# A change to a kernel

A Trainium2 kernel in Tile. Each change is traced through the code before it is run; then its result is given, and at the end why.

## The inputs

From the reference program:

~~~python
D_MODEL = 1024
BATCH = 1
SEQ = 2048
DEPTH = 1
ATT_HEADS = 8
ATT_KV_HEADS = 2
ATT_HEAD_DIM = 128
ATT_GROUP = ATT_HEADS // ATT_KV_HEADS
ROPE_THETA = 500000.0
ROPE_FRACTION = 4
IDX_HEADS = 4
IDX_DIM = 64
TOPK_MAX = 256
Q_BLOCK = 128
SSM_EXPAND = 2
SSM_D_INNER = SSM_EXPAND * D_MODEL
SSM_HEAD_DIM = 64
SSM_HEADS = SSM_D_INNER // SSM_HEAD_DIM
SSM_GROUPS = 4
SSM_STATE = 128
SSM_CONV = 4
SSM_CHUNK = 128
N_BRANCHES = 2
EPS = 1e-6
ATT_Q_DIM = ATT_HEADS * ATT_HEAD_DIM
ATT_KV_DIM = ATT_KV_HEADS * ATT_HEAD_DIM
ATT_ROT_DIM = ATT_HEAD_DIM // ROPE_FRACTION
IDX_ROT_DIM = IDX_DIM // ROPE_FRACTION
SSM_CONV_DIM = SSM_D_INNER + 2 * SSM_GROUPS * SSM_STATE
IN_SPLITS = (ATT_Q_DIM, ATT_KV_DIM, ATT_KV_DIM, ATT_Q_DIM, IDX_HEADS * IDX_DIM, IDX_DIM, IDX_HEADS,
             SSM_D_INNER, SSM_CONV_DIM, SSM_HEADS, N_BRANCHES * D_MODEL)
IN_DIM = sum(IN_SPLITS)
kernel_name = "hybrid_dsa_mamba2_gated_block"
_drawn_inputs = setup_inputs
def setup_inputs(seed: int = 0) -> dict:
    key = jax.random.key(seed)
    ks = jax.random.split(key, 24)
    nrm = jax.random.normal
    f32 = jnp.float32
    dt0 = jnp.exp(jax.random.uniform(ks[14], (DEPTH, SSM_HEADS), dtype=f32)
                  * (np.log(0.1) - np.log(0.001)) + np.log(0.001))
    return {
        "x": nrm(ks[0], (BATCH, SEQ, D_MODEL), f32),
        "c": nrm(ks[1], (BATCH, D_MODEL), f32),
        "positions": jnp.broadcast_to(jnp.arange(SEQ, dtype=jnp.int32)[None, :], (BATCH, SEQ)),
        "ada_w": nrm(ks[2], (DEPTH, D_MODEL, 3 * D_MODEL), f32) * (0.5 * D_MODEL ** -0.5),
        "ada_b": nrm(ks[3], (DEPTH, 3 * D_MODEL), f32) * 0.01,
        "norm_g": 1.0 + 0.1 * nrm(ks[4], (DEPTH, D_MODEL), f32),
        "w_in": nrm(ks[5], (DEPTH, D_MODEL, IN_DIM), f32) * D_MODEL ** -0.5,
        "q_norm_g": 1.0 + 0.1 * nrm(ks[6], (DEPTH, ATT_HEAD_DIM), f32),
        "k_norm_g": 1.0 + 0.1 * nrm(ks[7], (DEPTH, ATT_HEAD_DIM), f32),
        "idx_k_ln_g": 1.0 + 0.1 * nrm(ks[8], (DEPTH, IDX_DIM), f32),
        "idx_k_ln_b": 0.01 * nrm(ks[9], (DEPTH, IDX_DIM), f32),
        "conv_w": nrm(ks[10], (DEPTH, SSM_CONV, SSM_CONV_DIM), f32) * SSM_CONV ** -0.5,
        "conv_b": 0.01 * nrm(ks[11], (DEPTH, SSM_CONV_DIM), f32),
        "dt_bias": dt0 + jnp.log(-jnp.expm1(-dt0)),
        "a_log": jnp.log(jax.random.uniform(ks[12], (DEPTH, SSM_HEADS), f32, 1.0, 16.0)),
        "d_skip": 1.0 + 0.1 * nrm(ks[13], (DEPTH, SSM_HEADS), f32),
        "ssm_norm_g": 1.0 + 0.1 * nrm(ks[15], (DEPTH, SSM_D_INNER), f32),
        "w_branch_att": nrm(ks[16], (DEPTH, ATT_Q_DIM, D_MODEL), f32) * ATT_Q_DIM ** -0.5,
        "w_branch_ssm": nrm(ks[17], (DEPTH, SSM_D_INNER, D_MODEL), f32) * SSM_D_INNER ** -0.5,
        "w_out": nrm(ks[18], (DEPTH, D_MODEL, D_MODEL), f32) * D_MODEL ** -0.5,
    }
def setup_inputs(seed=0):
    import zlib
    import numpy as np
    out = dict(_drawn_inputs(seed))
    spreads = {}
    factors = {'ada_b': 8.0,
     'q_norm_g': 8.0,
     'k_norm_g': 8.0,
     'idx_k_ln_g': 8.0,
     'idx_k_ln_b': 42.59,
     'conv_b': 8.0,
     'd_skip': 5.792,
     'ssm_norm_g': 3.251}
    for name, (base, spread) in spreads.items():
        noise = np.random.default_rng([zlib.crc32(name.encode()), seed]).standard_normal(out[name].shape)
        drawn = base * np.exp(spread * noise) if base else spread * noise
        out[name] = jnp.asarray(drawn.astype(out[name].dtype))
    for name, factor in factors.items():
        out[name] = (out[name] * factor).astype(out[name].dtype)
    return out
~~~

## The kernel

This version passes the check below. Parts that the changes do not touch are left out, as marked.

~~~python
import math
from contextlib import ExitStack
import numpy as _np
import concourse.bass as bass
import concourse.tile as tile
from concourse import mybir
import concourse._compat as _compat
def _warn_once_fixed(msg, *args, **kwargs):
    pass
_compat.warn_once_per_call_stack = _warn_once_fixed
_compat.log.warn_once_per_call_stack = _warn_once_fixed
try:
# ... lines 13 to 19 left out
U8 = mybir.dt.uint8
I8 = mybir.dt.int8
AF = mybir.ActivationFunctionType
OP = mybir.AluOpType
AX = mybir.AxisListType
PSUM = bass.MemoryType.PSUM
DRAM = bass.MemoryType.DRAM
P = 128
D = 1024
KC = D // P
HD = 128
# ... lines 31 to 35 left out
SH = 32
SG = 4
SP = 64
EPS = 1e-6
# ... lines 40 to 42 left out
C_Q, C_K, C_V, C_ZA = 0, 1024, 1280, 1536
C_QI, C_DT, C_G = 2560, 8004, 8036
C_ZS, C_X, C_B, C_C = 2884, 4932, 6980, 7492
def inv_freq(rot):
    return _np.power(_np.float32(THETA), -(_np.arange(0, rot, 2, dtype=_np.float32) / _np.float32(rot))).astype(_np.float32)
class Layer:
    def __init__(self, ctx, tc, a, out):
        self.ctx, self.tc, self.nc, self.a, self.out = ctx, tc, tc.nc, a, out
        self.S = a["x"].shape[1]
        self.HT = self.S // 2
        self.NT = self.S // P
        self.topk = min(256, self.S // 4)
        self.dram = ctx.enter_context(tc.tile_pool(name="scratch", bufs=1, space=DRAM))
        self.const = ctx.enter_context(tc.tile_pool(name="const", bufs=1))
        self.bg, self.credit, self.done, self.ps = [], 0.0, set(), {}
    def pump(self, us):
        self.credit = min(self.credit + us, 40.0)
        while self.credit > 0 and self.bg:
            try:
                r = next(self.bg[0])
                if r == 0:
                    break
                self.credit -= r
            except StopIteration:
                self.bg.pop(0)
    def drain(self):
        while self.bg:
            try:
                if next(self.bg[0]) == 0:
                    raise RuntimeError("background work waits for what never comes")
            except StopIteration:
                self.bg.pop(0)
    def banks(self, ctx, name, side="left", **bufs):
# ... lines 76 to 78 left out
    def bank(self, tag):
        pool, n = self.ps[tag]
        return pool.tile([P, 512], F32, name=tag, tag=tag, bufs=n)
    def mm3(self, ps, sh, sl, mh, ml, start, stop):
        t = self.nc.tensor
        t.matmul(ps, sh, mh, start=start, stop=False)
        t.matmul(ps, sl, mh, start=False, stop=False)
        t.matmul(ps, sh, ml, start=False, stop=stop)
    def rsqrt(self, pool, v, n, eps=EPS, scale=1.0):
        nc = self.nc
        w = pool.tile([P, n], F32, name="rs_w", tag="rs_w", bufs=2)
        i = pool.tile([P, n], I32, name="rs_i", tag="rs_i", bufs=2)
        y = pool.tile([P, n], F32, name="rs_y", tag="rs_y", bufs=3)
        s = pool.tile([P, n], F32, name="rs_s", tag="rs_s", bufs=2)
        nc.vector.tensor_scalar(w, v, scale, eps, op0=OP.mult, op1=OP.add)
        nc.vector.tensor_scalar(i, w.bitcast(I32), 1, None, op0=OP.logical_shift_right)
        nc.vector.tensor_scalar(y.bitcast(I32), i, -1.0, 1597463007.0, op0=OP.mult, op1=OP.add)
        for _ in range(3):
            nc.vector.tensor_tensor(s, y, y, op=OP.mult)
            nc.vector.scalar_tensor_tensor(s, s, -0.5, w, op0=OP.mult, op1=OP.mult)
            nc.vector.scalar_tensor_tensor(y, s, 1.5, y, op0=OP.add, op1=OP.mult)
        return y
    def consts(self):
        nc, a, c = self.nc, self.a, self.const
        self.ident = c.tile([P, P], F32, name="ident")
        nc.gpsimd.memset(self.ident, 0.0)
        nc.gpsimd.affine_select(self.ident, self.ident, pattern=[[-1, P]], compare_op=OP.not_equal,
                                fill=1.0, base=0, channel_multiplier=1)
        self.ones = c.tile([P, P], F32, name="ones")
        nc.gpsimd.memset(self.ones, 1.0)
# ... lines 109 to 121 left out
        cp = tmp.enter_context(self.tc.tile_pool(name="cols", bufs=1))
        va = cp.tile([P, P], F32, name="va")
        vb = cp.tile([P, P], F32, name="vb")
        nc.vector.memset(va, 0.0)
        nc.vector.memset(vb, 0.0)
        nc.sync.dma_start(va[0:8], a["c"].rearrange("b (k p) -> (b k) p", p=P))
        nc.sync.dma_start(va[8:16], a["norm_g"].rearrange("b (k p) -> (b k) p", p=P))
        nc.sync.dma_start(va[16:32], a["ada_b"][:, 0:2 * D].rearrange("b (k p) -> (b k) p", p=P))
        pos_i = cp.tile([self.NT, P], I32, name="pos_i")
        nc.sync.dma_start(pos_i, a["positions"].rearrange("b (t p) -> (b t) p", p=P))
        nc.vector.tensor_copy(va[32:32 + self.NT], pos_i)
# ... lines 133 to 138 stand in the diff
        self.ca = c.tile([P, P], F32, name="ca")
        self.cb = c.tile([P, P], F32, name="cb")
        nc.vector.tensor_copy(self.ca, pt[:, 0:P])
        nc.vector.tensor_copy(self.cb, pt[:, P:2 * P])
        tmp.close()
        self.sc = c.tile([P, KC], F32, name="sc")
        nc.scalar.activation(self.sc, self.ca[:, 0:8], AF.Silu)
# ... lines 146 to 153 left out
        self.dtb = bcast("dtb", a["dt_bias"], SH)
        self.neg_a = bcast("neg_a", a["a_log"], SH)
        self.dsk = bcast("dsk", a["d_skip"], SH)
    def rope_tables(self):
        nc, c, NT = self.nc, self.const, self.NT
        nf = ROPE_HALF + IDX_HALF
        with self.tc.tile_pool(name="rope", bufs=1) as p:
            inv = p.tile([P, nf], F32, name="inv")
            for i, v in enumerate(list(inv_freq(2 * ROPE_HALF)) + list(inv_freq(2 * IDX_HALF))):
                nc.gpsimd.memset(inv[:, i:i + 1], float(v))
            ang = p.tile([P, NT, nf], F32, name="ang")
            for t in range(NT):
                nc.vector.tensor_scalar(ang[:, t], inv, self.ca[:, 32 + t:33 + t], None, op0=OP.mult)
            two_pi = 2 * math.pi
            c1 = 6.28125
            c2 = float(_np.float32(_np.round((two_pi - c1) * 2 ** 18) / 2 ** 18))
            c3 = float(_np.float32(two_pi - c1 - c2))
            self.cos = c.tile([P, NT, nf], F32, name="cos")
            self.sin = c.tile([P, NT, nf], F32, name="sin")
            for tab, turn in ((self.sin, 0.0), (self.cos, 0.25)):
                n = p.tile([P, NT, nf], F32, name="n")
                r = p.tile([P, NT, nf], F32, name="r")
                ni = p.tile([P, NT, nf], I32, name="ni")
                nc.vector.tensor_scalar(n, ang, 1.0 / two_pi, turn, op0=OP.mult, op1=OP.add)
                nc.vector.tensor_copy(ni, n)
                nc.vector.tensor_copy(n, ni)
                nc.vector.scalar_tensor_tensor(r, n, -c1, ang, op0=OP.mult, op1=OP.add)
                nc.vector.scalar_tensor_tensor(r, n, -c2, r, op0=OP.mult, op1=OP.add)
                nc.vector.scalar_tensor_tensor(r, n, -c3, r, op0=OP.mult, op1=OP.add)
                if turn:
                    nc.vector.tensor_scalar(r, r, two_pi * turn, None, op0=OP.add)
                m = p.tile([P, NT, nf], F32, name="m")
                nc.vector.tensor_scalar(m, r, math.pi, -two_pi, op0=OP.is_gt, op1=OP.mult)
                nc.vector.tensor_tensor(r, r, m, op=OP.add)
                nc.vector.tensor_scalar(m, r, -math.pi, two_pi, op0=OP.is_lt, op1=OP.mult)
# ... lines 189 to 261 stand in the diff
        lo = self.wpool.tile([P, 512], F32R, name="w_lo", tag="w_lo", bufs=self.wb)
        nc.scalar.copy(hi[:, :cols], raw[:, :cols])
        self.w_eng.tensor_tensor(lo[:, :cols], raw[:, :cols], hi[:, :cols].bitcast(F32), op=OP.subtract)
        return hi, lo
    def w_tok(self, segs):
        cols = sum(n for _, n in segs)
        res = []
        for k in range(KC):
            raw = self.wpool.tile([P, 512], F32, name="w_raw", tag="w_raw", bufs=3)
            o = 0
            for c0, n in segs:
                self.nc.sync.dma_start(raw[:, o:o + n], self.a["w_in"][0, k * P:(k + 1) * P, c0:c0 + n])
                o += n
            hi, lo = self.split_w(raw, cols)
            res.append((hi[:, :cols], lo[:, :cols]))
        return res
    def w_strip(self, c0):
        res = []
        w = self.a["w_in"][0].rearrange("(k p) c -> p k c", p=P)
        for j in range(2):
            raw = self.wpool.tile([P, 512], F32, name="w_raw", tag="w_raw", bufs=3)
            self.nc.sync.dma_start(raw.rearrange("p (k c) -> p k c", k=4), w[:, 4 * j:4 * j + 4, c0:c0 + P])
            hi, lo = self.split_w(raw)
            for k in range(4):
                res.append((hi[:, k * P:(k + 1) * P], lo[:, k * P:(k + 1) * P]))
        return res
    def proj_tok(self, w, t):
        cols = w[0][0].shape[1]
        ps = self.bank("mm")
        hi, lo = self.h[t // 4]
        s = slice((t % 4) * P, (t % 4 + 1) * P)
        for k in range(KC):
            self.mm3(ps[:, :cols], hi[:, k, s], lo[:, k, s], w[k][0], w[k][1], k == 0, k == KC - 1)
        return ps
    def proj_strip(self, w, s):
        ps = self.bank("mm")
        hi, lo = self.h[s]
        for k in range(KC):
            self.mm3(ps, w[k][0], w[k][1], hi[:, k], lo[:, k], k == 0, k == KC - 1)
        return ps
    def rope(self, pool, x1, x2, t0, nt, half, heads):
        nc = self.nc
        o = 0 if half == ROPE_HALF else ROPE_HALF
        sh = [P, nt, heads, half]
        cos = self.cos[:, t0:t0 + nt, None, o:o + half].to_broadcast(sh)
        sin = self.sin[:, t0:t0 + nt, None, o:o + half].to_broadcast(sh)
        t = [pool.tile([P, nt * heads * half], F32, name=f"ro{i}", tag=f"ro{i}", bufs=1).rearrange(
            "p (t h d) -> p t h d", t=nt, h=heads) for i in range(4)]
        nc.vector.tensor_tensor(t[0], x1, cos, op=OP.mult)
        nc.vector.tensor_tensor(t[1], x2, sin, op=OP.mult)
        nc.vector.tensor_tensor(t[2], x2, cos, op=OP.mult)
# ... lines 313 to 329 stand in the diff
            qh = qs.rearrange("p t (h d) -> p t h d", d=ID)
            self.rope(p, qh[..., 0:IDX_HALF], qh[..., IDX_HALF:2 * IDX_HALF], t0, 4, IDX_HALF, IH)
            qd = self.dram.tile([4 * P, 256], F32, name=f"qi{hf}_{g}")
            nc.scalar.dma_start(qd.rearrange("(t p) c -> p t c", p=P), qs)
            for i in range(4):
                self.qi[t0 + i] = qd[i * P:(i + 1) * P]
            kd = p.tile([P, 4, 2, ID], F32, name="kd", bufs=1)
            k = kd[:, :, 0]
            mu = p.tile([P, 4], F32, name="mu", bufs=2)
            var = p.tile([P, 4], F32, name="var", bufs=2)
            nc.vector.tensor_reduce(mu, e[:, :, 256:320], axis=AX.X, op=OP.add)
            nc.vector.tensor_scalar(mu, mu, 1.0 / ID, None, op0=OP.mult)
            nc.vector.tensor_tensor(k, e[:, :, 256:320], mu[:, :, None].to_broadcast([P, 4, ID]), op=OP.subtract)
            sq = kd[:, :, 1]
            nc.vector.tensor_tensor(sq, k, k, op=OP.mult)
            nc.vector.tensor_reduce(var, sq, axis=AX.X, op=OP.add)
            r = self.rsqrt(p, var, 4, scale=1.0 / ID)
            nc.vector.tensor_tensor(k, k, r[:, :, None].to_broadcast([P, 4, ID]), op=OP.mult)
            nc.vector.tensor_tensor(k, k, self.lng[:, None, :].to_broadcast([P, 4, ID]), op=OP.mult)
            nc.vector.tensor_tensor(k, k, self.lnb[:, None, :].to_broadcast([P, 4, ID]), op=OP.add)
            kh = kd[:, :, 0:1]
            self.rope(p, kh[..., 0:IDX_HALF], kh[..., IDX_HALF:2 * IDX_HALF], t0, 4, IDX_HALF, 1)
            nc.vector.tensor_copy(kd[:, :, 1], k)
            ps = self.bank("tr")
            for i in range(4):
                nc.tensor.transpose(ps[:, i * P:(i + 1) * P], kd[:, i].rearrange("p a d -> p (a d)"), self.ident)
            cs = slice(t0 * P, (t0 + 4) * P)
            h = p.tile([P, 512], F32R, name="kih", bufs=1)
            nc.scalar.copy(h[64:128], ps[64:128])
            nc.scalar.copy(self.kk[0:64, cs], ps[0:64])
            nc.vector.tensor_tensor(self.kk[64:128, cs], ps[64:128], h[64:128].bitcast(F32), op=OP.subtract)
    def pieces(self, n):
        res, o = [], 0
# ... lines 363 to 376 left out
        ps = self.bank("tr")
# ... lines 378 to 382 left out
        nc.vector.tensor_tensor(ql, ps, qh.bitcast(F32), op=OP.subtract)
# ... lines 384 to 399 left out
    def scores_of(self, blocks, tag):
        buf = self.spool.tile([P, 2048], F32, name="score" + tag, bufs=1)
        sc, o = [], 0
# ... lines 403 to 409 left out
    def count(self, sc, thr, op, cnt):
        for i, x in enumerate(sc):
            n = x.shape[1]
            junk = self.spool.tile([P, 2048], U8, name="junk", bufs=1)
            t = thr if isinstance(thr, float) else thr[:, i:i + 1]
            self.nc.vector.tensor_scalar(junk[:, :n], x, t, 0.0, op0=op, op1=OP.add, accum_out=cnt[:, i:i + 1])
    def search_exact(self, sc):
        nc, nb, k = self.nc, len(sc), float(self.topk)
        T, cand, acc = (self.small(nb, I32, n) for n in ("T", "cand", "accept"))
# ... lines 419 to 429 left out
    def search_sign(self, sc):
        nc, nb, k = self.nc, len(sc), float(self.topk)
        T, cand, acc = (self.small(nb, I32, n) for n in ("sT", "scand", "saccept"))
# ... lines 433 to 436 left out
        def signs(thr):
            for i, x in enumerate(sc):
                n = x.shape[1]
                junk = self.spool.tile([P, 2048], I8, name="sjunk", bufs=1)
                nc.scalar.activation(junk[:, :n], x, AF.Sign, scale=-1.0, bias=thr[:, i:i + 1],
                                     accum_out=sg[:, i:i + 1])
        nc.vector.memset(T, 0)
        signs(T.bitcast(F32))
        nc.vector.tensor_tensor(acc, sg, lim, op=OP.is_le)
        nc.vector.tensor_scalar(T, acc, 1.0, None, op0=OP.subtract)
# ... lines 447 to 453 left out
        one, lo, hi, c = (self.small(nb, I32, n) for n in ("s_one", "s_lo", "s_hi", "s_c"))
        nc.vector.tensor_scalar(one, T, 0.0, None, op0=OP.is_ge)
        nc.vector.tensor_scalar(one, one, 2.0, -1.0, op0=OP.mult, op1=OP.add)
        nc.vector.tensor_scalar(lo, T, 0xFFFF, None, op0=OP.bitwise_and)
        nc.vector.tensor_scalar(hi, T, 16, 0xFFFF, op0=OP.logical_shift_right, op1=OP.bitwise_and)
        nc.vector.tensor_tensor(lo, lo, one, op=OP.add)
        nc.vector.tensor_scalar(c, lo, 65535.5, None, op0=OP.is_ge)
        nc.vector.tensor_tensor(hi, hi, c, op=OP.add)
        nc.vector.tensor_scalar(c, lo, 0.0, None, op0=OP.is_lt)
        nc.vector.tensor_tensor(hi, hi, c, op=OP.subtract)
        nc.vector.tensor_scalar(lo, lo, 0xFFFF, None, op0=OP.bitwise_and)
        nc.vector.tensor_scalar(hi, hi, 16, None, op0=OP.logical_shift_left)
        nc.vector.tensor_tensor(cand, hi, lo, op=OP.bitwise_or)
# ... lines 467 to 502 left out
    def select(self, bd, ba):
# ... lines 504 to 510 left out
        T = [None, None]
# ... lines 512 to 523 left out
    def qk_norm(self, src, t0, nt, heads, g):
        nc, p = self.nc, self.work
        ss = p.tile([P, nt * heads], F32, name="qss", tag="qss", bufs=2)
        xh = src.rearrange("p t (h d) -> p t h d", d=HD)
        for t in range(nt):
            for h in range(heads):
                junk = p.tile([P, HD], BF16, name="qjunk", tag="qjunk", bufs=1)
# ... lines 531 to 537 left out
    def kv(self, hf):
        nc, p = self.nc, self.work
        nt = self.HT // P
        w = self.w_tok([(C_K, 512)])
        for t in range(0, nt, 2):
# ... lines 543 to 554 left out
            for h in range(2):
                pt = self.bank("tr")
                for i in range(2):
                    nc.tensor.transpose(pt[:, i * P:(i + 1) * P], ke[:, i, h * HD:(h + 1) * HD], self.ident)
                kh = p.tile([P, 256], F32R, name="kh", bufs=1)
                kl = p.tile([P, 256], F32R, name="kl", bufs=1)
                nc.scalar.copy(kh, pt[:, :256])
                nc.vector.tensor_tensor(kl, pt[:, :256], kh.bitcast(F32), op=OP.subtract)
                nc.scalar.dma_start(self.k_hi[hf][h, :, t * P:(t + 2) * P], kh.bitcast(F32))
                nc.scalar.dma_start(self.k_lo[hf][h, :, t * P:(t + 2) * P], kl.bitcast(F32))
            self.pump(10.0 * self.rate - 4.5)
    def queries(self, hf):
        nc, p = self.nc, self.work
        nt = self.HT // P
        for c in range(2):
            w = self.w_tok([(C_Q + 512 * c, 512)])
            for t in range(0, nt, 2):
                qe = p.tile([P, 2, 512], F32, name="qe", bufs=2)
                for i in range(2):
                    ps = self.proj_tok(w, t + i)
                    nc.scalar.copy(qe[:, i], ps)
# ... lines 576 to 578 left out
                self.pump(10.4 * self.rate - 4.0)
    def z_ssm(self, hf):
        nc, p = self.nc, self.work
        nt = self.HT // P
        for c in range(4):
            w = self.w_tok([(C_ZS + 512 * c, 512)])
            for t in range(nt):
                ps = self.proj_tok(w, t)
                e = p.tile([P, 512], F32, name="ev", tag="ev", bufs=2)
# ... lines 588 to 640 stand in the diff
        m = nt * SH
        with self.tc.tile_pool(name=f"dts{hf}", bufs=1, side="right") as p:
            x = self.dt[hf].rearrange("p t h -> p (t h)")
            u = p.tile([P, m], F32, name="u")
            z = p.tile([P, m], F32, name="z")
            z2 = p.tile([P, m], F32, name="z2")
            nc.scalar.activation(u, x, AF.Abs)
            nc.scalar.activation(u, u, AF.Exp, scale=-1.0)
# ... lines 649 to 661 left out
            adt = p.tile([P, nt, SH], F32, name="adt")
            nc.vector.tensor_tensor(adt, self.dt[hf], self.neg_a[:, None, :].to_broadcast([P, nt, SH]), op=OP.mult)
            adt = adt.rearrange("p t h -> p (t h)")
            ps = self.bank("bg")
            nc.tensor.matmul(ps[:, :m], self.tri, adt, start=True, stop=True)
            ac = c.tile([P, nt, SH], F32, name="acum", tag="acum", bufs=1)
            acf = ac.rearrange("p t h -> p (t h)")
            nc.vector.tensor_copy(acf, ps[:, :m])
            ps = self.bank("bg")
            nc.tensor.matmul(ps[:, :m], self.ones, adt, start=True, stop=True)
            ea = c.tile([P, nt, SH], F32, name="ea", tag="ea", bufs=1)
            cd = c.tile([P, nt, SH], F32, name="cd", tag="cd", bufs=1)
# ... lines 674 to 681 left out
            for o in range(0, m, P):
                pt = self.bank("tr")
# ... lines 684 to 687 left out
    def ssd(self, hf):
        nt = self.HT // P
        for c in range(nt):
            first = hf == 0 and c == 0
            last = hf == 1 and c == nt - 1
            ss = self.ssd_pool.tile([P, SG], F32, name="sss", bufs=2)
# ... lines 694 to 701 left out
    def ssd_group(self, hf, c, g, first, last, ss):
        nc, p = self.nc, self.ssd_pool
        ac, ea, cd, ds = self.sv[hf]
        tk = slice(c * P, (c + 1) * P)
# ... lines 706 to 713 left out
        r0 = c * SH + 8 * g
        nc.sync.dma_start(e, self.acT[hf][r0:r0 + 8].rearrange("h l -> (h l)")[None, :].to_broadcast([P, 8 * P]).rearrange(
            "p (h l) -> p h l", h=8))
        bT, cT, bt = (p.tile([P, P], F32, name=n, bufs=2) for n in ("bT", "cT", "bt"))
# ... lines 718 to 720 left out
        x = p.tile([P, 512], F32, name="sx", bufs=2)
        z = p.tile([P, 512], F32, name="sz", bufs=2)
        nc.sync.dma_start(x, self.xs[hf][tk, g * 512:(g + 1) * 512])
        nc.sync.dma_start(z, self.zs[hf][tk, g * 512:(g + 1) * 512])
        ch, cl, bh, bl = (p.tile([P, P], F32R, name=n, bufs=2) for n in ("ch", "cl", "bh", "bl"))
# ... lines 726 to 730 left out
        nc.scalar.activation(e, e, AF.Exp, scale=-1.0)
        ps = self.bank("bg")
# ... lines 733 to 770 left out
        nc.scalar.activation(z, y, AF.Square, accum_out=ss)
# ... lines 772 to 774 left out
        tk = slice(c * P, (c + 1) * P)
        nc.vector.tensor_scalar(y, y, r, None, op0=OP.mult)
        pt = self.bank("tr")
# ... lines 778 to 784 left out
        nc, HT, nt = self.nc, self.HT, self.HT // P
        p = self.apool
        res = {}
# ... lines 788 to 798 left out
        HT = self.HT
        res = [(0, o, o, m) for o, m in self.pieces(min(n, HT))]
# ... lines 801 to 805 left out
        nt = self.HT // P
        hf, t = divmod(b, nt)
        n = (b + 1) * P
        tk = slice(t * P, (t + 1) * P)
# ... lines 810 to 816 left out
        pt = self.bank("tr")
# ... lines 818 to 822 left out
        nc.vector.tensor_tensor(ql, pt, qh.bitcast(F32), op=OP.subtract)
# ... lines 824 to 851 left out
        nt = self.HT // P
# ... lines 853 to 890 left out
        u, sc, steps = start(0)
        for _ in sc:
# ... lines 893 to 909 left out
    def prep_w(self, pool, tag, bufs, src, g=None):
# ... lines 911 to 913 left out
        hi = p.tile([P, 512], F32R, name=tag + "h", tag=tag + "h", bufs=bufs)
        lo = p.tile([P, 512], F32R, name=tag + "l", tag=tag + "l", bufs=bufs)
# ... lines 916 to 930 left out
    def split_m(self, src, shape=None):
# ... lines 932 to 934 left out
        hi = p.tile([P, 512], F32R, name="bmh", bufs=4)
        lo = p.tile([P, 512], F32R, name="bml", bufs=4)
        nc.scalar.copy(hi, raw)
        nc.vector.tensor_tensor(lo, raw, hi.bitcast(F32), op=OP.subtract)
        return hi, lo
    def branches(self):
        nc, p = self.nc, self.tp
        sbs = self.S // 512
# ... lines 943 to 945 left out
        for mh in range(2):
            for s in range(sbs):
                hf, ls = divmod(s, sb_h)
                tk = slice(ls * 512, (ls + 1) * 512)
                mg = [None] * 4
                nxt_e, nxt_l = [], []
                for br, (nk, ws) in enumerate(((8, early), (16, late))):
                    acc = [self.bank(f"br{i}") for i in range(4)]
                    for k in range(nk):
                        h, l = self.split_m((self.oT if br == 0 else self.yT)[hf][k * P:(k + 1) * P, tk])
                        for i in range(4):
                            cs = slice(i * P, (i + 1) * P)
# ... lines 958 to 960 left out
                    for i in range(4):
                        m0 = br * D + mh * 512 + i * P
                        g = p.tile([P, 512], F32, name="bg", bufs=4)
# ... lines 964 to 967 left out
                        else:
# ... lines 969 to 971 left out
                            r0 = mh * 512 + i * P
# ... lines 973 to 975 left out
        self.ws = [early, late]
    def output(self):
        nc, p = self.nc, self.tp
        gate = p.tile([P, D], F32, name="gate")
        nc.sync.dma_start(gate, self.gate_d.to_broadcast([P, D]))
        for t in range(self.NT):
            s, i = divmod(t, 4)
            tk = slice(i * P, (i + 1) * P)
            m = [self.split_m(self.mT[s][j * 512:(j + 1) * 512, tk].rearrange("(k c) l -> c k l", c=P), 4)
                 for j in range(2)]
            for c in range(2):
                cs = slice(c * 512, (c + 1) * 512)
                x = p.tile([P, 512], F32, name="bg", bufs=4)
# ... lines 989 to 1000 left out
        while not all(k in self.done for k in keys):
            yield 0
    def phase_bg(self):
        tc = self.tc
        yield from self.wait("idx")
# ... lines 1006 to 1008 left out
        for hf, part in enumerate((rounds[:cut], rounds[cut:])):
            with tc.tile_pool(name=f"search{hf}", bufs=1, side="right") as self.spool:
                for bd, ba in part:
                    yield from self.select(bd, ba)
            yield from self.wait(f"ssm{hf}")
            self.ssd_scalars(hf)
            yield 8.0
            with tc.tile_pool(name=f"ssd{hf}", bufs=1, side="right") as self.ssd_pool:
                yield from self.ssd(hf)
        yield from self.wait("att")
# ... lines 1019 to 1023 left out
    def batches(self, blocks):
        left, res = sorted(blocks, reverse=True), []
        while left:
            g, room = [], 16
            for b in list(left):
                if b + 1 <= room:
                    g.append(b)
                    room -= b + 1
                    left.remove(b)
            res.append(g)
        return res
    def run(self):
        nc, tc, S, HT = self.nc, self.tc, self.S, self.HT
        nt = HT // P
        d = self.dram.tile
        self.qi, self.dt, self.sv = {}, {}, {}
        h2 = range(2)
        self.q = [d([HT, D], F32, name=f"q{i}") for i in h2]
        self.k_hi = [d([2, HD, HT], F32, name=f"khi{i}") for i in h2]
        self.k_lo = [d([2, HD, HT], F32, name=f"klo{i}") for i in h2]
        self.v_hi = [d([HT, 256], F32, name=f"vhi{i}") for i in h2]
        self.v_lo = [d([HT, 256], F32, name=f"vlo{i}") for i in h2]
        self.za = [d([D, HT], F32, name=f"za{i}") for i in h2]
        self.gt = [d([2 * D, HT], F32, name=f"gt{i}") for i in h2]
        self.zs = [d([HT, 2 * D], F32, name=f"zs{i}") for i in h2]
        self.xs = [d([HT, 2 * D], F32, name=f"xs{i}") for i in h2]
        self.bT = [d([512, HT], F32, name=f"bT{i}") for i in h2]
        self.cT = [d([512, HT], F32, name=f"cT{i}") for i in h2]
        self.bt = [d([HT, 512], F32, name=f"bt{i}") for i in h2]
        self.acT = [d([nt * SH, P], F32, name=f"acT{i}") for i in h2]
        self.oT = [d([D, HT], F32, name=f"oT{i}") for i in h2]
        self.yT = [d([2 * D, HT], F32, name=f"yT{i}") for i in h2]
# ... lines 1056 to 1061 stand in the diff
        kkp = self.ctx.enter_context(tc.tile_pool(name="kkp", bufs=1, side="right"))
# ... lines 1063 to 1107 stand in the diff
            self.attention()
            self.drain()
        banks.close()
        self.banks(self.ctx, "ps_end", br0=2, br1=2, br2=2, br3=2)
        self.wbp = self.ctx.enter_context(tc.tile_pool(name="wb", bufs=1))
        self.tp = self.ctx.enter_context(tc.tile_pool(name="tail", bufs=1))
        self.branches()
        self.output()
_INS = ['x', 'c', 'positions', 'ada_w', 'ada_b', 'norm_g', 'w_in', 'q_norm_g', 'k_norm_g', 'idx_k_ln_g', 'idx_k_ln_b',
# ... lines 1117 to 1121 left out
def kernel(**inputs):
    import concourse.bacc as _bacc
    from concourse.bass_utils import run_bass_kernel_spmd as _run
    nc = _bacc.Bacc("TRN2", target_bir_lowering=False, num_devices=1)
    arrays, aps = {}, {}
    for name in _INS:
        v = _np.ascontiguousarray(inputs[name])
        arrays[f"in_{name}_dram"] = v
        aps[name] = nc.dram_tensor(f"in_{name}_dram", v.shape, mybir.dt.from_np(v.dtype), kind="ExternalInput").ap()
    shape = inputs["x"].shape
    out = nc.dram_tensor("out_0_dram", shape, F32, kind="ExternalOutput").ap()
# ... lines 1133 to 1136 left out
~~~

## The check

Each version is built for the chip and then run in the instruction-level simulator with its race detector on. The run must end, and the outputs must be finite and agree with the reference within bounds. A version can fail by a data race, a semaphore race, a deadlock, NaN or inf, wrong values, a read of memory that it has not written, or a refusal by the build. The simulator fills memory that was never written with NaN and refuses most reads of bytes that still belong to an earlier tile. Tile gives a tile its slot at its first write; tiles of one tag take their slots in the order in which the code first writes them, while other ready work may be reordered; a deadlock over slots is found when the kernel is built. The race detector takes semaphore waits and drains, with what follows from them, as order. Queue order serves between TensorE's matmuls and transposes, except in the row-tile case below; on another engine it does not order a compute instruction's write after an earlier compute instruction's read, whatever the distance. It also counts as data races, when nothing orders them, two engines on one PSUM bank and 32-partition quadrant, reads included; two matmuls from different row tiles of one tiling mode into one bank and quadrant; and two Pool instructions in which different Q7 cores both read or both write the same 16 partitions, the cores being counted from each operand's start partition. A wait on an engine's compute instruction covers its earlier compute instructions. Most reads of SBUF or PSUM bytes last written under another tensor's name are refused, padding included.

## Change 1, to the kernel above

~~~diff
--- before.py
+++ after.py
@@ -133,6 +133,7 @@
         nc.sync.dma_start(va[48:64], a["ssm_norm_g"].rearrange("b (k p) -> (b k) p", p=P))
         nc.sync.dma_start(vb[0:96], a["conv_w"].rearrange("b t (k p) -> (b t k) p", p=P))
         nc.sync.dma_start(vb[96:120], a["conv_b"].rearrange("b (k p) -> (b k) p", p=P))
+        nc.sync.dma_start(vb[120:128], a["ada_b"][:, 2 * D:].rearrange("b (k p) -> (b k) p", p=P))
         pt = self.bank("mm")
         nc.tensor.transpose(pt[:, 0:P], va, self.ident)
         nc.tensor.transpose(pt[:, P:2 * P], vb, self.ident)
@@ -189,73 +190,83 @@
                 nc.vector.tensor_tensor(r, r, m, op=OP.add)
                 nc.vector.tensor_scalar(r, r, 3.1415925, -3.1415925, op0=OP.min, op1=OP.max)
                 nc.scalar.activation(tab, r, AF.Sin)
-    def modulation(self):
+    def mod_load(self, pool, part):
+        res = []
+        for k in range(KC):
+            w = pool.tile([P, D], F32, name="adaw", tag="adaw", bufs=8)
+            self.nc.sync.dma_start(w, self.a["ada_w"][0, k * P:(k + 1) * P, part * D:(part + 1) * D])
+            res.append(w)
+        return res
+    def mod_cols(self, w, ps):
+        for i in range(KC):
+            for k in range(KC):
+                self.nc.tensor.matmul(ps[:, i:i + 1], w[k][:, i * P:(i + 1) * P], self.sc[:, k:k + 1], start=k == 0,
+                                      stop=k == KC - 1)
+    def modulation(self, pool):
         nc, c = self.nc, self.const
         self.shift = c.tile([P, KC], F32, name="shift")
         self.amp = c.tile([P, KC], F32, name="amp")
-        mod = c.tile([P, 2 * KC], F32, name="mod")
-        self.gate_d = self.dram.tile([1, D], F32, name="gate_d")
-        with self.tc.tile_pool(name="ada", bufs=1) as p:
-            def piece(j):
-                acc = p.tile([P, 512], F32, name="acc", bufs=2)
-                for k in range(KC):
-                    w = p.tile([P, 512], F32, name="w", bufs=8)
-                    nc.sync.dma_start(w, self.a["ada_w"][0, k * P:(k + 1) * P, j * 512:(j + 1) * 512])
-                    if k == 0:
-                        nc.vector.tensor_scalar(acc, w, self.sc[:, 0:1], None, op0=OP.mult)
-                    else:
-                        nc.vector.scalar_tensor_tensor(acc, w, self.sc[:, k:k + 1], acc, op0=OP.mult, op1=OP.add)
-                ps = self.bank("mm")
-                nc.tensor.matmul(ps, self.ones, acc, start=True, stop=True)
-                return ps
-            for j in range(4):
-                ps = piece(j)
-                for i in range(4):
-                    scr = p.tile([P, P], F32, name="scr", bufs=2)
-                    nc.vector.scalar_tensor_tensor(scr, ps[:, i * P:(i + 1) * P], 1.0, self.ident, op0=OP.mult,
-                                                   op1=OP.mult, accum_out=mod[:, 4 * j + i:4 * j + i + 1])
-            nc.vector.tensor_tensor(mod, mod, self.ca[:, 16:32], op=OP.add)
-            nc.vector.tensor_copy(self.shift, mod[:, 0:KC])
-            nc.vector.scalar_tensor_tensor(self.amp, mod[:, KC:], 1.0, self.ca[:, 8:16], op0=OP.add, op1=OP.mult)
-            def gate():
-                gb = p.tile([1, D], F32, name="gb")
-                nc.sync.dma_start(gb, self.a["ada_b"][:, 2 * D:])
-                for j in (4, 5):
-                    ps = piece(j)
-                    s = slice((j - 4) * 512, (j - 3) * 512)
-                    nc.vector.tensor_tensor(gb[:, s], gb[:, s], ps[0:1], op=OP.add)
-                nc.sync.dma_start(self.gate_d, gb)
-            gate()
-    def norm_half(self, hf, hb=2):
-        nc = self.nc
+        for part in range(2):
+            ps = self.bank("mm")
+            self.mod_cols(self.mod_load(pool, part), ps)
+            b = self.ca[:, 16 + 8 * part:24 + 8 * part]
+            if part == 0:
+                nc.vector.tensor_tensor(self.shift, ps[:, 0:KC], b, op=OP.add)
+            else:
+                nc.vector.tensor_tensor(self.amp, ps[:, 0:KC], b, op=OP.add)
+                nc.vector.scalar_tensor_tensor(self.amp, self.amp, 1.0, self.ca[:, 8:16], op0=OP.add, op1=OP.mult)
+    def mod_gate(self, pool):
+        nc, p = self.nc, pool
+        ps = self.bank("tr")
+        self.mod_cols(self.mod_load(pool, 2), ps)
+        g = p.tile([P, P], F32, name="gcol")
+        nc.vector.memset(g, 0.0)
+        nc.vector.tensor_tensor(g[:, 0:KC], ps[:, 0:KC], self.gb, op=OP.add)
+        pt = self.bank("tr")
+        nc.tensor.transpose(pt[:, 0:P], g, self.ident)
+        nc.vector.tensor_copy(g[0:KC], pt[0:KC, 0:P])
+        nc.sync.dma_start(self.gate_d.rearrange("b (k p) -> (b k) p", p=P), g[0:KC])
+    def x_pair(self, row):
+        nc, p = self.nc, self.xpool
+        x = p.tile([P, 2, D], F32, name="x", bufs=self.xb)
+        nc.sync.dma_start(x, self.a["x"][0, row:row + 2 * P, :].rearrange("(t p) d -> p t d", p=P))
+        ss = p.tile([P, 2], F32, name="ss", bufs=2)
+        for t in range(2):
+            junk = p.tile([P, 512], F32, name="h", bufs=2)
+            nc.scalar.activation(junk.bitcast(U8)[:, 0:D], x[:, t], AF.Square, accum_out=ss[:, t:t + 1])
+        r = self.rsqrt(p, ss, 2, scale=1.0 / D)
+        for t in range(2):
+            nc.vector.tensor_scalar(x[:, t], x[:, t], r[:, t:t + 1], None, op0=OP.mult)
+        return x
+    def h_steps(self, h, x, half, tags):
+        nc, p = self.nc, self.xpool
+        hi, lo = h
+        cs = slice(half * 256, half * 256 + 256)
+        for k in range(0, KC, 2):
+            ps = self.bank(tags[(k // 2) % len(tags)])
+            for j in range(2):
+                for t in range(2):
+                    o = j * 256 + t * P
+                    nc.tensor.transpose(ps[:, o:o + P], x[:, t, (k + j) * P:(k + j + 1) * P], self.ident)
+            e = p.tile([P, 512], F32, name="h", bufs=2).rearrange("p (j l) -> p j l", j=2)
+            for j in range(2):
+                nc.scalar.activation(e[:, j], ps[:, j * 256:(j + 1) * 256], AF.Identity,
+                                     bias=self.shift[:, k + j:k + j + 1], scale=self.amp[:, k + j:k + j + 1])
+            nc.vector.tensor_copy(hi[:, k:k + 2, cs], e)
+            nc.vector.tensor_tensor(lo[:, k:k + 2, cs], e, hi[:, k:k + 2, cs].bitcast(F32), op=OP.subtract)
+            yield
+    def h_new(self):
         sbs = self.HT // 512
-        res = []
-        with self.tc.tile_pool(name="xn", bufs=1) as p:
-            for s in range(sbs):
-                hi = self.hpool.tile([P, KC, 512], F32R, name="h_hi", tag="h_hi", bufs=sbs)
-                lo = self.hpool.tile([P, KC, 512], F32R, name="h_lo", tag="h_lo", bufs=sbs)
-                ss = p.tile([P, 4], F32, name="ss", bufs=2)
-                xs = []
-                for t in range(4):
-                    x = p.tile([P, D], F32, name="x", bufs=4)
-                    r0 = hf * self.HT + s * 512 + t * P
-                    nc.sync.dma_start(x, self.a["x"][0, r0:r0 + P, :])
-                    junk = p.tile([P, D], U8, name="junk", bufs=1)
-                    nc.scalar.activation(junk, x, AF.Square, accum_out=ss[:, t:t + 1])
-                    xs.append(x)
-                r = self.rsqrt(p, ss, 4, scale=1.0 / D)
-                for t in range(4):
-                    nc.vector.tensor_scalar(xs[t], xs[t], r[:, t:t + 1], None, op0=OP.mult)
-                for k in range(KC):
-                    ps = self.bank("mm")
-                    for t in range(4):
-                        nc.tensor.transpose(ps[:, t * P:(t + 1) * P], xs[t][:, k * P:(k + 1) * P], self.ident)
-                    h = p.tile([P, 512], F32, name="h", bufs=hb)
-                    nc.scalar.activation(h, ps, AF.Identity, bias=self.shift[:, k:k + 1], scale=self.amp[:, k:k + 1])
-                    nc.vector.tensor_copy(hi[:, k], h)
-                    nc.vector.tensor_tensor(lo[:, k], h, hi[:, k].bitcast(F32), op=OP.subtract)
-                res.append((hi, lo))
-        self.h = res
+        return tuple(self.hpool.tile([P, KC, 512], F32R, name=n, tag=n, bufs=sbs) for n in ("h_hi", "h_lo"))
+    def h_gen(self, s, row, tags):
+        x = [self.x_pair(row)]
+        yield
+        h = self.h_new()
+        for half in range(2):
+            if half == 0:
+                x.append(self.x_pair(row + 256))
+            yield from self.h_steps(h, x[half], half, tags)
+        self.h[s] = h
     def split_w(self, raw, cols=512):
         nc = self.nc
         hi = self.wpool.tile([P, 512], F32R, name="w_hi", tag="w_hi", bufs=self.wb)
@@ -313,17 +324,20 @@
         nc.vector.tensor_tensor(t[3], x1, sin, op=OP.mult)
         nc.vector.tensor_tensor(x1, t[0], t[1], op=OP.subtract)
         nc.vector.tensor_tensor(x2, t[2], t[3], op=OP.add)
-    def indexer_inputs(self, hf, w):
+    def indexer_inputs(self, hf, w, g, beside):
         nc, p = self.nc, self.work
         nt = self.HT // P
-        self.dt[hf] = self.const.tile([P, nt, SH], F32, name=f"dt{hf}")
-        for g in range(nt // 4):
+        if hf not in self.dt:
+            self.dt[hf] = self.const.tile([P, nt, SH], F32, name=f"dt{hf}")
+        if True:
             t0 = hf * nt + 4 * g
             e = p.tile([P, 4, 324], F32, name="ie", bufs=1)
             for i in range(4):
                 ps = self.proj_tok(w, 4 * g + i)
                 nc.scalar.copy(e[:, i], ps[:, 0:324])
                 nc.vector.tensor_tensor(self.dt[hf][:, 4 * g + i], ps[:, 324:356], self.dtb, op=OP.add)
+                for _ in range(2):
+                    next(beside, None)
             nc.vector.tensor_scalar(self.wix[:, t0:t0 + 4], e[:, :, 320:324], IH ** -0.5, None, op0=OP.mult)
             qs = e[:, :, 0:256]
             nc.vector.tensor_scalar(qs, qs, ID ** -0.5, None, op0=OP.mult)
@@ -588,53 +602,61 @@
                 nc.scalar.activation(e, ps, AF.Silu)
                 nc.scalar.dma_start(self.zs[hf][t * P:(t + 1) * P, c * 512:(c + 1) * 512], e)
                 self.pump(5.2 * self.rate)
-    def strips(self, hf, c0, n, func, dst):
+    def strip_jobs(self, hf, kind):
+        if kind == "xbc":
+            return [(C_X + j * P, self.xbc_unit, (hf, j)) for j in range(24)]
+        return ([(C_ZA + j * P, self.gate_unit, (hf, j, AF.Silu, self.za[hf])) for j in range(8)] +
+                [(C_G + j * P, self.gate_unit, (hf, j, AF.Sigmoid, self.gt[hf])) for j in range(16)])
+    def strips(self, jobs):
+        for c0, unit, args in jobs:
+            w = self.w_strip(c0)
+            for s in range(self.HT // 512):
+                unit(self.proj_strip(w, s), s, *args)
+    def strip_block(self, jobs, ws, s, beside=iter(())):
+        for (_, unit, args), w in zip(jobs, ws):
+            unit(self.proj_strip(w, s), s, *args)
+            for _ in range(-(-10 // len(jobs))):
+                next(beside, None)
+        for _ in beside:
+            pass
+    def gate_unit(self, ps, s, hf, j, func, dst):
         nc, p = self.nc, self.work
-        for j in range(n):
-            w = self.w_strip(c0 + j * P)
-            for s in range(self.HT // 512):
-                ps = self.proj_strip(w, s)
-                e = p.tile([P, 512], F32, name="ev", tag="ev", bufs=2)
-                nc.scalar.activation(e, ps, func)
-                nc.scalar.dma_start(dst[j * P:(j + 1) * P, s * 512:(s + 1) * 512], e)
-                self.pump(5.2 * self.rate)
-    def xbc(self, hf):
+        e = p.tile([P, 512], F32, name="ev", tag="ev", bufs=2)
+        nc.scalar.activation(e, ps, func)
+        nc.scalar.dma_start(dst[j * P:(j + 1) * P, s * 512:(s + 1) * 512], e)
+        self.pump(5.2 * self.rate)
+    def xbc_unit(self, ps, s, hf, j):
         nc, p = self.nc, self.work
         sbs = self.HT // 512
-        for j in range(24):
-            w = self.w_strip(C_X + j * P)
-            for s in range(sbs):
-                ps = self.proj_strip(w, s)
-                xr = p.tile([P, 515], F32, name="xr", bufs=2)
-                halo = self.halo[:, j]
-                if hf == 0 and s == 0:
-                    nc.vector.memset(xr[:, 0:3], 0.0)
-                else:
-                    nc.vector.tensor_copy(xr[:, 0:3], halo)
-                nc.scalar.copy(xr[:, 3:515], ps)
-                if not (hf == 1 and s == sbs - 1):
-                    nc.vector.tensor_copy(halo, xr[:, 512:515])
-                y = p.tile([P, 512], F32, name="cv", bufs=2)
-                nc.vector.tensor_scalar(y, xr[:, 0:512], self.cb[:, j:j + 1], self.cb[:, 96 + j:97 + j], op0=OP.mult,
-                                        op1=OP.add)
-                for k in range(1, 4):
-                    nc.vector.scalar_tensor_tensor(y, xr[:, k:k + 512], self.cb[:, 24 * k + j:24 * k + j + 1], y,
-                                                   op0=OP.mult, op1=OP.add)
-                nc.scalar.activation(y, y, AF.Silu)
-                tk = slice(s * 512, (s + 1) * 512)
-                if j >= 16:
-                    d, jj = (self.bT[hf], j - 16) if j < 20 else (self.cT[hf], j - 20)
-                    nc.scalar.dma_start(d[jj * P:(jj + 1) * P, tk], y)
-                if j < 20:
-                    pt = self.bank("tr")
-                    for i in range(4):
-                        nc.tensor.transpose(pt[:, i * P:(i + 1) * P], y[:, i * P:(i + 1) * P], self.ident)
-                    e = p.tile([P, 512], F32, name="ev", tag="ev", bufs=2)
-                    nc.scalar.copy(e, pt)
-                    d, jj = (self.xs[hf], j) if j < 16 else (self.bt[hf], j - 16)
-                    nc.scalar.dma_start(d[tk, jj * P:(jj + 1) * P].rearrange("(t p) c -> p t c", p=P),
-                                        e.rearrange("p (t c) -> p t c", t=4))
-                self.pump(5.6 * self.rate - 2.3)
+        xr = p.tile([P, 515], F32, name="xr", bufs=2)
+        halo = self.halo[:, j]
+        if hf == 0 and s == 0:
+            nc.vector.memset(xr[:, 0:3], 0.0)
+        else:
+            nc.vector.tensor_copy(xr[:, 0:3], halo)
+        nc.scalar.copy(xr[:, 3:515], ps)
+        if not (hf == 1 and s == sbs - 1):
+            nc.vector.tensor_copy(halo, xr[:, 512:515])
+        y = p.tile([P, 512], F32, name="cv", bufs=2)
+        nc.vector.tensor_scalar(y, xr[:, 0:512], self.cb[:, j:j + 1], self.cb[:, 96 + j:97 + j], op0=OP.mult, op1=OP.add)
+        for k in range(1, 4):
+            nc.vector.scalar_tensor_tensor(y, xr[:, k:k + 512], self.cb[:, 24 * k + j:24 * k + j + 1], y, op0=OP.mult,
+                                           op1=OP.add)
+        nc.scalar.activation(y, y, AF.Silu)
+        tk = slice(s * 512, (s + 1) * 512)
+        if j >= 16:
+            d, jj = (self.bT[hf], j - 16) if j < 20 else (self.cT[hf], j - 20)
+            nc.scalar.dma_start(d[jj * P:(jj + 1) * P, tk], y)
+        if j < 20:
+            pt = self.bank("tr")
+            for i in range(4):
+                nc.tensor.transpose(pt[:, i * P:(i + 1) * P], y[:, i * P:(i + 1) * P], self.ident)
+            e = p.tile([P, 512], F32, name="ev", tag="ev", bufs=2)
+            nc.scalar.copy(e, pt)
+            d, jj = (self.xs[hf], j) if j < 16 else (self.bt[hf], j - 16)
+            nc.scalar.dma_start(d[tk, jj * P:(jj + 1) * P].rearrange("(t p) c -> p t c", p=P),
+                                e.rearrange("p (t c) -> p t c", t=4))
+        self.pump(5.6 * self.rate - 2.3)
     def ssd_scalars(self, hf):
         nc, c = self.nc, self.const
         nt = self.HT // P
@@ -1056,6 +1078,7 @@
         self.mT = [d([D, 512], F32, name=f"mT{i}") for i in range(S // 512)]
         self.mask = {b: d([P, (b + 1) * P], BF16, name=f"mask{b}") for b in range(self.NT) if (b + 1) * P > self.topk}
         self.rate = 0.85
+        self.turn = 2
         banks = ExitStack()
         self.banks(banks, "ps_bg", side="right", tr=2, bg=4)
         self.outer = self.ctx
@@ -1063,45 +1086,67 @@
         with ExitStack() as st:
             self.banks(st, "ps_mm", mm=2)
             self.consts()
-            self.rope_tables()
             self.wix = self.const.tile([P, self.NT, IH], F32, name="wix")
             self.halo = self.const.tile([P, 24, 3], F32, name="halo")
             self.state = self.const.tile([P, SG, 512], F32, name="state")
-            self.modulation()
+            self.gb = self.const.tile([P, KC], F32, name="gb")
+            nc.vector.tensor_copy(self.gb, self.cb[:, 120:128])
+            self.gate_d = self.dram.tile([1, D], F32, name="gate_d")
+            self.h = [None] * (HT // 512)
             self.hpool = st.enter_context(tc.tile_pool(name="hpool", bufs=1))
             self.wpool = st.enter_context(tc.tile_pool(name="wpool", bufs=1))
-            self.wb = 9
+            self.wb = 8
             self.w_eng = nc.gpsimd
             self.bg.append(self.phase_bg())
             self.kk = kkp.tile([P, S], F32R, name="kk")
-            with tc.tile_pool(name="idx", bufs=1) as self.work:
+            with tc.tile_pool(name="idx", bufs=1) as self.work, tc.tile_pool(name="xn", bufs=1) as self.xpool, \
+                    tc.tile_pool(name="ada", bufs=1, side="right") as ada:
+                self.xb = 2
+                blocks = [(hf, s) for hf in (1, 0) for s in range(HT // 512)]
+                gens = [self.h_gen(s, hf * HT + s * 512, ("tr", "bg")) for hf, s in blocks]
+                next(gens[0])
+                self.modulation(ada)
                 w = self.w_tok([(C_QI, 324), (C_DT, 32)])
-                for hf in (1, 0):
-                    self.norm_half(hf)
-                    self.indexer_inputs(hf, w)
+                self.rope_tables()
+                for _ in gens[0]:
+                    pass
+                for i, (hf, s) in enumerate(blocks):
+                    nxt = gens[i + 1] if i + 1 < len(blocks) else iter(())
+                    self.indexer_inputs(hf, w, s, nxt)
+                    for _ in nxt:
+                        pass
+                self.mod_gate(ada)
             self.done.add("idx")
             def qkv(hf):
                 with tc.tile_pool(name=f"qkv{hf}", bufs=1) as self.work:
                     self.kv(hf)
                     self.queries(hf)
-            def ssm_inputs(hf):
-                with tc.tile_pool(name=f"xbc{hf}", bufs=1) as self.work:
-                    self.xbc(hf)
-                    self.done.add(f"xbc{hf}")
-                    self.z_ssm(hf)
-                    self.done.add(f"ssm{hf}")
-            def gates(hf):
-                with tc.tile_pool(name=f"strips{hf}", bufs=1) as self.work:
-                    self.strips(hf, C_ZA, 8, AF.Silu, self.za[hf])
-                    self.strips(hf, C_G, 16, AF.Sigmoid, self.gt[hf])
             qkv(0)
-            ssm_inputs(0)
-            gates(0)
-            self.norm_half(1, hb=1)
-            ssm_inputs(1)
+            with tc.tile_pool(name="strips0", bufs=1) as self.work:
+                self.strips(self.strip_jobs(0, "xbc"))
+                self.z_ssm(0)
+                self.done.add("ssm0")
+                left, right = self.strip_jobs(0, "gate"), self.strip_jobs(1, "xbc")
+                n = self.turn
+                self.strips(left[:-n])
+                with tc.tile_pool(name="xn1", bufs=1) as self.xpool:
+                    self.xb = 1
+                    gens = [self.h_gen(i, HT + i * 512, ("tr",)) for i in range(2)]
+                    next(gens[0])
+                    wl, left = [self.w_strip(j[0]) for j in left[-n:]], left[-n:]
+                    self.strip_block(left, wl, 0)
+                    self.strip_block(left, wl, 1, gens[0])
+                    next(gens[1])
+                    wr = [self.w_strip(j[0]) for j in right[:n]]
+                    self.strip_block(right[:n], wr, 0, gens[1])
+                self.strip_block(right[:n], wr, 1)
+                self.strips(right[n:])
+                self.z_ssm(1)
+                self.done.add("ssm1")
             qkv(1)
             self.w_eng = nc.vector
-            gates(1)
+            with tc.tile_pool(name="strips1", bufs=1) as self.work:
+                self.strips(self.strip_jobs(1, "gate"))
         with ExitStack() as st:
             self.banks(st, "ps_att", ao=2)
             self.apool = st.enter_context(tc.tile_pool(name="att", bufs=1))
~~~

### Trace

1. Hunks in order.
- `consts`: one more DMA into `vb[120:128]`.
- `modulation`: column matmuls from tag `adaw` (8 slots of 4 KiB) into one `mm` bank per part. `mod_gate` uses two `tr` banks and `gcol`.
- `norm_half` becomes `x_pair`, `h_steps`, `h_new` and `h_gen`. The tags are `x` (`bufs=self.xb`), `ss`, `h` (2), `rs_*`, `h_hi`/`h_lo` (2 each, sbs = 1024//512) and banks `tr`/`bg`.
- `indexer_inputs` handles one group and advances `beside`.
- `strips`/`xbc` become job lists with `strip_block`.
- `run`: new order, `wb` 9 to 8, pools `idx`, `xn`, `ada`, then `strips0` with `xn1` inside it, where `self.xb = 1`.

2. Is the gate bias right? `vb` is memset, then rows 120..127 take `ada_b[2D + 128k + p]`. The transpose puts these in `cb[p, 120+k]`, and `tensor_copy(self.gb, self.cb[:, 120:128])` follows the writing of `cb`. Conv columns end at 96+23 = 119, so there is no overlap. This closes.

3. Do the `mod_cols` groups spoil each other in one bank? For i=0, k runs 0..7 into column 0, with start at k=0. Then i=1 starts with `first_mm`, which by the Trainium skill's PSUM page clears the bank's bits but not its data. Column 0 is already complete and receives no further matmul; column 7 is last. `start=k == 0` with k as the inner loop closes this. The 8 `adaw` tiles of a part are all live, which is exactly 8 slots; part 1's loads wait for part 0's matmuls, which need nothing of part 1.

4. Is the modulation value right? `lhsT = w[k][:, 128i:128i+128]` and `rhs = sc[:, k]` give ada column 128i+m on partition m, as `shift`/`amp` need. In `amp`, the bias is added first, then `(amp + 1) * norm_g` with `ca[:, 8:16]`. Each Vector operation has at most one PSUM input. In `mod_gate`, `g[p,k]` is transposed to row k, position p, and stored as `(k p)`. All 128 columns of `g` are defined by the memset. This closes.

5. The first-phase h ring: blocks are (1,0), (1,1), (0,0), (0,1). The generator for block 2 is advanced within the indexer work on block 1 and takes block 0's slot, whose readers (`proj_tok` with t//4 = 0) have been issued already. Block 3 takes block 1's slot during block 2. At the end `self.h` holds half 0 twice over, s = 0 and 1, which `qkv(0)` wants. `self.h[s] = h` is set only at exhaustion, and the loop `for _ in nxt: pass` forces that.

6. The first-phase x ring with `xb = 2`: block 0 writes pair A, then pair B, then consumes A (half 0) and B (half 1). Pair C of block 1 waits on A, all of whose transposes were emitted before C. B needs no release, since it has the second slot. No cycle here.

7. The `strips0` phase, h and w rings. `left` is 24 jobs, n = 2. `strip_block(left, wl, 0)` reads old `h[0]`; only afterwards does gens[0] write that slot, during reads of old `h[1]`. gens[1] then takes old `h[1]`'s slot after `strip_block(left, wl, 1)`. `wl` uses 2 jobs × 2 = 4 slots and `wr` 4 more, so `wb = 8` holds them. The halo for half 1, s=0 was written by half 0, s=1. This closes.

8. The x ring in `xn1` with `self.xb = 1`. The first `next(gens[0])` emits pair A (rows 1024..1279) into the only `x` slot and stops at the first `yield`. The next advance, inside `strip_block(left, wl, 1, gens[0])`, runs `if half == 0: x.append(self.x_pair(row + 256))`. So pair B is emitted before `h_steps(h, x[0], 0, ("tr",))`, which is A's consumer. Can B simply wait for A's slot while the transposes of A run ahead? The DMA into B needs A released, and A's release depends on all its accessors: 4 k-steps (k = 0, 2, 4, 6) of 4 transposes each.

9. Can those 16 transposes all run without B? Each k-step takes a `tr` bank, of which `ps_bg` has `tr=2`. Steps k=0 and k=2 can fill two banks. Step k=4 needs a bank back, which needs `nc.scalar.activation(e[:, j], ps...)` of step 0, whose output `e` is `p.tile([P, 512], F32, name="h", bufs=2)`.

10. Is that `e` free to be written? In `x_pair`, `junk = p.tile([P, 512], F32, name="h", bufs=2)` is in the same pool under the same name; the other printed untagged tiles (`ch, cl, bh, bl` built with `name=n`) only make sense as separate rings if the name keys the ring. B's two junk tiles come ahead of A's first `e` in code order, and tiles of one tag are first written in that order. Junk of B is written by `activation(junk..., x[:, t], AF.Square)`, which reads B and so needs B's DMA.

11. Following the circle: DMA of B waits on A's release; A's release waits on the transposes of k=4 and k=6; k=4 waits on a `tr` bank held by k=0; that bank waits on `e` of k=0; `e` waits in tag `h` behind B's junk; B's junk waits on the DMA of B. Reordering other ready work does not help, since no link is a mere queue position. At best two transposed groups run ahead, and even a bank left free by other `tr` users cannot make 2 into 4.

12. Does the circle form in the first phase too? There B has its own slot, so its junk is written at once and `e` follows. That is why only `xb = 1` closes it. For half 1 of gens[0] no pair is appended, so the trouble is at half 0.

13. Remaining places. `z_ssm` and `strips` run with both h halves whole. `strip_block`'s default `iter(())` is shared but empty. The mark `xbc0` is no longer added; printed waits name `idx`, `ssm{hf}` and `att`, and other lines of `phase_bg` are left out, so nothing is concluded. Space: `xn1` needs 8 KiB of x plus 4 KiB of `h` and small tiles, while `wpool` shrinks by 4 KiB; the total with the search pool cannot be formed.

14. Weighing: no wrong value, bank conflict or unwritten read was found in the first phase. The slot circle of steps 8 to 11 is independent of timing and should be met as the kernel is built, before anything is simulated. The residual doubt is whether the shared name makes one ring and whether space refuses the build earlier. The forecast is a deadlock over the single `x` slot in `xn1`.

Verdict before the run: it deadlocks (chance of passing: 7 in 100).

### Result

The version deadlocked.

~~~text
DeadlockException: Deadlock detected!
Tile x_11497 (needed by I-11498, InstDMACopy from kernel.py::232) is waiting for a slot of tag 'x' (without tag= or offset=, a tile's tag is its name) of pool 'xn1' (bufs=1); all of that tag's slots are held by x_11218.
Tile tr_11542 (needed by I-11543, InstMatmult from kernel.py::250) is waiting for a slot of tag 'tr' (without tag= or offset=, a tile's tag is its name) of pool 'ps_bg' (bufs=2); all of that tag's slots are held by tr_11522, tr_11532.
Tile bh_12434 (needed by I-12438, InstTensorCopy from kernel.py::749) is waiting for a slot of tag 'bh' (without tag= or offset=, a tile's tag is its name) of pool 'ssd0' (bufs=2); all of that tag's slots are held by bh_12054, bh_12223.
Tile sx_12428 (needed by I-12430, InstDMACopy from kernel.py::745) is waiting for a slot of tag 'sx' (without tag= or offset=, a tile's tag is its name) of pool 'ssd0' (bufs=2); all of that tag's slots are held by sx_12048, sx_12217.
Tile sz_12429 (needed by I-12431, InstDMACopy from kernel.py::746) is waiting for a slot of tag 'sz' (without tag= or offset=, a tile's tag is its name) of pool 'ssd0' (bufs=2); all of that tag's slots are held by sz_12049, sz_12218.
Tile sth_12246 (needed by I-12248, InstTensorCopy from kernel.py::766) is waiting for a slot of tag 'shi' of pool 'ssd0' (bufs=2); all of that tag's slots are held by sth_12077, sxh_12099.
Tile ch_12432 (needed by I-12436, InstTensorCopy from kernel.py::749) is waiting for a slot of tag 'ch' (without tag= or offset=, a tile's tag is its name) of pool 'ssd0' (bufs=2); all of that tag's slots are held by ch_12052, ch_12221.
Tile bt_12912 (needed by I-12915, InstDMACopy from kernel.py::742) is waiting for a slot of tag 'bt' (without tag= or offset=, a tile's tag is its name) of pool 'ssd0' (bufs=2); all of that tag's slots are held by bt_12424, bt_12648.
[cut]
~~~

## Trying a fix

Steps 8 to 11 found this fault: `x_11497` is pair B, refused the one `x` slot that `x_11218`, pair A, holds, and `tr_11542` waits behind `tr_11522` and `tr_11532`. With `self.xb = 1`, B can be emitted after A's `h_steps`; a second slot would cost 8 KiB.

~~~diff
--- before.py
+++ after.py
@@ -264,5 +264,5 @@
         h = self.h_new()
         for half in range(2):
-            if half == 0:
+            if half == 2 - self.xb:
                 x.append(self.x_pair(row + 256))
             yield from self.h_steps(h, x[half], half, tags)
~~~

With one slot, B and its junk tiles now follow all of A's transposes and `e` tiles, so every wait points backwards. `x[1]` still exists before half 1 reads it, and with `xb = 2` the first phase is unchanged. No tile or byte is added. What remains is whatever the deadlock hid: a space total that the printed lines do not give, a second slot circle, or a simulator fault. The printed rings show none, so passing is likely. Chance of passing: 86 in 100.

The patched version passed the check.

The run confirms that emitting the second pair after the first pair's `h_steps` removes the cycle and that no second fault stood behind it; the patched version was not run on a chip. The patch cures the fault and adds no tile. It gives up no possible overlap of the two loads, since one `x` slot cannot hold both pairs. Setting `self.xb = 2` in `xn1` is another place, at 8 KiB more, untried.

## Why change 1 failed

The deciding rule is the stated check's: tiles of one tag are first written in code order, and a slot is free only after the last use of the tile in it. So where a tile is emitted ahead of its slot's remaining consumers, those consumers may not wait, directly or through another ring, for anything that needs the new tile. Before the change, `norm_half` had four `x` slots for the four tiles of a 512-row block, and its `junk` did not share a tag with `h`.

On a chip. The build stops while the instructions are being ordered, so no program exists and nothing reaches a chip.

The trace in hindsight. The forecast was right, and by the real cause, which steps 8 to 11 decided.

Step 10's reading that the name keys the ring was inferred from `ch, cl, bh, bl`; the message settles it with "without tag= or offset=, a tile's tag is its name". The link through tag `h` stands in no printed line of the message; it is read from the code. Step 14's doubt that space might refuse the build first is settled too: the deadlock was reported, and the patched version, with the same tiles, passed. That pass also closes what step 13 left open for the check: the unseen lines of `phase_bg` and the space total. The trace named no second fault, and none showed.

To carry over. When a generator that prefetches a tile is reused with fewer slots than the tiles it holds at once, check whether the prefetch is emitted before the held tile's consumers, and whether those consumers wait, directly or through another ring such as a shared tag of helper tiles, for anything that needs the prefetched tile.
